# A change to a kernel

A Trainium2 kernel in Tile. Each change is traced through the code before it is run; then its result is given, and at the end why.

## The inputs

From the reference program:

~~~python
D_MODEL = 1024
BATCH = 1
SEQ = 256
DEPTH = 2
N_EVEN = (DEPTH + 1) // 2
N_ODD = DEPTH // 2
MLSTM_HEADS = 4
MLSTM_HEAD_DIM = 128
MLSTM_W = MLSTM_HEADS * MLSTM_HEAD_DIM
MLSTM_CHUNK = 128
CONV_K = 4
NSA_HEADS = 8
NSA_GROUPS = 2
NSA_HPG = NSA_HEADS // NSA_GROUPS
NSA_HEAD_DIM = 64
NSA_W = NSA_HEADS * NSA_HEAD_DIM
NSA_KV_W = NSA_GROUPS * NSA_HEAD_DIM
CMP_LEN = 32
CMP_STRIDE = 16
CMP_HIDDEN = 128
SEL_BLOCK = 64
SEL_TOPK = 16
WINDOW = 512
Q_BLOCK = 128
ROPE_THETA = 500000.0
ROPE_DIM = NSA_HEAD_DIM // 4
EVEN_MIX_W = MLSTM_W + NSA_W
MLSTM_SPLITS = (MLSTM_W,) * 5 + (MLSTM_HEADS, MLSTM_HEADS)
NSA_SPLITS = (NSA_W,) + (NSA_KV_W,) * 6 + (3 * NSA_HEADS, NSA_W)
MLSTM_COLS = sum(MLSTM_SPLITS)
NSA_COLS = sum(NSA_SPLITS)
EVEN_IN_COLS = MLSTM_COLS + NSA_COLS
HGRN_HEADS = 8
HGRN_HEAD_DIM = 128
HGRN_W = HGRN_HEADS * HGRN_HEAD_DIM
HGRN_CHUNK = 64
ODD_IN_COLS = 4 * HGRN_W
EPS = 1e-6
NEG = -1e30
N_MIXERS = 3
POOL_WINDOWS = (2, 4, 8, 16)
SGU_CHUNK = 128
def setup_inputs(seed=0):
    out = dict(first_inputs(seed))
    for name, value in second_inputs(seed + 1).items():
        if name != "x":
            out[name + "_2"] = value
    return out
def setup_inputs(seed=0):
    import zlib
    import numpy as np
    out = dict(_drawn_inputs(seed))
    spreads = {}
    factors = {'norm_w': 2.876,
     'mlstm_conv_b': 22.182,
     'mlstm_head_norm': 8.0,
     'nsa_q_norm': 8.0,
     'nsa_k_norm': 8.0,
     'cmp_k_pos': 8.0,
     'cmp_v_pos': 3.764,
     'hgrn_head_norm': 20.189,
     'sgu_ln_g_2': 38.056,
     'sgu_ln_b_2': 200.0,
     'sgu_b_s_2': 26.128,
     'od_b_in': 4.008,
     'ada_b_2': 8.0,
     'norm_mix_g_2': 5.767,
     'norm_mlp_g_2': 8.0,
     'pool_w_2': 2.799,
     'pool_scale_2': 8.0}
    for name, (base, spread) in spreads.items():
        noise = np.random.default_rng([zlib.crc32(name.encode()), seed]).standard_normal(out[name].shape)
        drawn = base * np.exp(spread * noise) if base else spread * noise
        out[name] = __import__('jax').numpy.asarray(drawn.astype(out[name].dtype))
    for name, factor in factors.items():
        out[name] = (out[name] * factor).astype(out[name].dtype)
    return out
~~~

## The kernel

This version passes the check below. Parts that the changes do not touch are left out, as marked.

~~~python
from contextlib import ExitStack
import concourse.bass as bass
import concourse.tile as tile
import numpy as np
from concourse import mybir
from concourse._compat import with_exitstack
F32 = mybir.dt.float32
F32R = mybir.dt.float32r
BF16 = mybir.dt.bfloat16
U32 = mybir.dt.uint32
AF = mybir.ActivationFunctionType
ALU = mybir.AluOpType
AX = mybir.AxisListType
PSUM = bass.MemoryType.PSUM
D = 1024
T = 256
KT = 8
DFF = 4096
EPS = 1e-6
NEG = -1e30
EV_TILES = [
    "kc", "vc", "ks", "kw", "nq0", "nq1", "nq2", "nq3", "G", "sv0", "sv1",
# ... lines 23 to 25 left out
LEVELS = (0, 1, 2, 4, 8, 16, 32, 64, 128)
class _Columns:
    def __init__(self, *parts):
        self.at, n = {}, 0
        for name, width in parts:
            self.at[name] = (n, width)
            n += width
        self.n = n
    def of(self, tile_, name):
        a, w = self.at[name]
        return tile_[:, a : a + w]
PRM = _Columns(
    ("ev_b", 35), ("f_bias", 1), ("conv_w", 32), ("conv_b", 8),
    ("m_norm", 4), ("q_norm", 1), ("k_norm", 3), ("ck_pos", 16), ("cv_pos", 16),
    ("od_b", 24), ("lb", 16), ("h_norm", 8), ("ada_b", 96), ("mix_g", 16),
    ("mlp_g", 16), ("pool_s", 8), ("final_g", 8),
    ("ln_g", 8), ("ln_b", 8),
)
CST = _Columns(
    ("ident", 128), ("blk", 128), ("perm", 128), ("cos", 256), ("sin", 256),
    ("mneg", 128), ("nneg", 128), ("cneg", 32), ("valid", 2),
)
CS2 = _Columns(("lvl", 192), ("band", 1536), ("triu", 128))
ROWS = {"v": (0, 512), "sv": (512, 256), "iv": (768, 1024), "b_s": (1792, 1024), "c": (2816, 1024)}
@with_exitstack
def tile_kernel(ctx: ExitStack, tc: tile.TileContext, io: dict, out: bass.AP):
    nc = tc.nc
    V, S, G, PE = nc.vector, nc.scalar, nc.gpsimd, nc.tensor
    count = [0]
    def mk(pool, shape, dtype=F32, tag=None, bufs=None):
        count[0] += 1
        kw = {} if bufs is None else {"bufs": bufs}
        return pool.tile(list(shape), dtype, tag=tag or f"t{count[0]}", name=f"{tag or 't'}_{count[0]}", **kw)
    base = ctx.enter_context(tc.tile_pool(name="base", bufs=1))
    wpool = ctx.enter_context(tc.tile_pool(name="wpool", bufs=1))
    psg = ctx.enter_context(tc.tile_pool(name="psg", bufs=3, space=PSUM))
    psm = ctx.enter_context(tc.tile_pool(name="psm", bufs=2, space=PSUM))
    psa = ctx.enter_context(tc.tile_pool(name="psa", bufs=1, space=PSUM))
    def gbank():
        return mk(psg, [128, 512], F32, "g")
    banks = [0]
    def mbank(i=None):
        if i is None:
            banks[0] ^= 1
            i = banks[0]
        return mk(psm, [128, 512], F32, f"m{i}")
    def after(ins, befores):
        dep = mybir.DependencyInfo(mybir.DependencyClass.NoSync, mybir.DependencyReason.DATA)
        for b in befores:
            tc.add_manual_dep(ins.ins, b.ins.name, dep, reason="order")
        return ins
    cst = mk(base, [128, CST.n], F32, "cst")
    prm = mk(base, [128, PRM.n], F32, "prm")
    norm_w = mk(base, [128, 16], F32, "norm_w")
    xT = mk(base, [128, KT, T], F32, "xT")
    nc.scalar.dma_start(norm_w, io["norm_w"])
    def load_x(k):
        nc.sync.dma_start(xT[:, k : k + 2, :], io["xT"][k // 2].rearrange("p (k t) -> p k t", k=2))
    def P(name, i=None, n=1):
        a, w = PRM.at[name]
        return prm[:, a : a + w] if i is None else prm[:, a + i : a + i + n]
    def C(name):
        return CST.of(cst, name)
    cs2 = mk(base, [128, 192], F32, "cs2")
    lvl = cs2[:, 0:192].rearrange("p (l j) -> p l j", l=6)
    ident = C("ident")
    eps = mk(base, [128, 1], F32, "eps")
    G.memset(eps, EPS)
    lneps = mk(base, [128, 1], F32, "lneps")
    G.memset(lneps, 1e-5)
    ones = mk(base, [128, 128], F32, "ones")
    G.memset(ones, 1.0)
    def warm(n):
        ps = mbank()
        for _ in range(n):
            PE.matmul(ps[:, 0:128], ones, ones, start=True, stop=True)
    ident_bf = mk(base, [128, 128], BF16, "identbf")
    def load_constants():
        nc.sync.dma_start(cst, io["cst"])
        nc.sync.dma_start(cs2, io["cs2"][:, 0:192])
        V.tensor_copy(ident_bf, ident)
    def bcast_rows(pool, name):
        a, n = ROWS[name]
        t = mk(pool, [128, n], F32, f"row_{name}")
        src = io["rows"]
        nc.sync.dma_start(t, bass.AP(tensor=src.tensor, offset=src.offset + a, ap=[[0, 128], [1, n]]))
        return t
    lead = [0]
    def load_raw(src, n=2048):
        raw = mk(wpool, [128, 2048], F32, "raw", bufs=3)
        nc.sync.dma_start(raw[:, :n], src)
        return raw
    def split_w(raw, piece, halves=False):
        hi = mk(wpool, [128, 1024], F32R, "whi", bufs=4)
        lo = mk(wpool, [128, 1024], F32R, "wlo", bufs=4)
        r = raw[:, piece * 1024 : (piece + 1) * 1024]
        with tc.high_priority(offset=lead[0]):
            for c in [slice(0, 1024)] if not halves else [slice(0, 512), slice(512, 1024)]:
                S.copy(hi[:, c], r[:, c])
                V.tensor_sub(lo[:, c], r[:, c], hi[:, c])
        return hi, lo
    class Weights:
        def __init__(self, src):
            self.src, self.raw, self.split = src, {}, {}
        def first(self, c0, c1, src):
            if not self.raw:
                self.raw[0] = mk(wpool, [128, 2048], F32, "raw", bufs=3)
            nc.scalar.dma_start(self.raw[0][:, c0:c1], src)
        def ahead(self, i, n):
            self.split = {i: self.piece(i, n, True)}
        def piece(self, i, n, halves=False):
            if i in self.split:
                return self.split.pop(i)
            c = i // 2
            if c not in self.raw:
                self.raw = {c: load_raw(self.src(c))}
            hi, lo = split_w(self.raw[c], i % 2, halves)
            return [w.rearrange("p (k n) -> p k n", n=n) for w in (hi, lo)]
    def tile_T(ps, w, i, pair):
        wh, wl = w.piece(i, 128)
        mm_T(ps, lambda k: wh[:, k, :], lambda k: wl[:, k, :], pair.hi, pair.lo, range(KT))
    def tiles_tok(w, i, pair, n, evict):
        ps = [gbank()[:, :n] for _ in range(2)]
        m = 1024 // n
        for part in range(KT // m):
            wh, wl = w.piece(i + part, n)
            for tb in range(2):
                ts_ = slice(tb * 128, tb * 128 + 128)
                for j in range(m):
                    k = part * m + j
# ... lines 156 to 161 left out
    def split(hi, lo, full):
        S.copy(hi, full)
        V.tensor_sub(lo, full, hi)
    def mm_T(ps, wh, wl, ah, al, ks, first=True, last=True):
        for i, k in enumerate(ks):
            st = first and i == 0
            sp = last and i == len(ks) - 1
            PE.matmul(ps, wh(k), ah(k), start=st, stop=False)
            PE.matmul(ps, wh(k), al(k), start=False, stop=False)
            PE.matmul(ps, wl(k), ah(k), start=False, stop=sp)
    act = ctx.enter_context(tc.tile_pool(name="act", bufs=4))
    tmp = ctx.enter_context(tc.tile_pool(name="tmp", bufs=2))
    class Pair:
        def __init__(self, extra=0, pool=act):
            self.w, self.parts, self.pool = T + extra, {}, pool
        def part(self, p):
            if p not in self.parts:
                self.parts[p] = [mk(self.pool, [128, 4, T + 2], F32R, t)[:, :, : self.w] for t in ("ahi", "alo")]
            return self.parts[p]
        def hi(self, k):
            return self.part(k // 4)[0][:, k % 4, :]
        def lo(self, k):
            return self.part(k // 4)[1][:, k % 4, :]
        def put(self, k, full):
            split(self.hi(k), self.lo(k), full)
    def rstd_from(ps, scale, r):
        tab[0].activation(r, ps, AF.Ln, bias=eps, scale=scale)
        tab[0].activation(r, r, AF.Exp, scale=-0.5)
    tab = [None]
    class Norm:
        def __init__(self, gain=None, shift=None, two=True):
            self.gain, self.acc, self.ps, self.pair = gain, None, None, None
            if gain is not None:
                self.pair = Pair(0 if shift is None else 2)
            self.shift, self.two = shift, two
        def feed(self, k, i=None):
            self.operand(k)
            self.square(k, i)
# ... lines 200 to 228 left out
        def column(self):
            pt = mbank()
            for tb in range(2):
                PE.transpose(pt[:, tb * 128 : tb * 128 + 128], self.r[:, tb * 128 : tb * 128 + 128], ident)
            c = mk(base, [128, 2], F32, "rcol", bufs=2)
            V.tensor_copy(c, pt[:, 0:256].rearrange("p (b n) -> p b n", b=2)[:, :, 0])
            return c
        def scaled(self, ps):
            t = mk(tmp, [128, T], F32, "nt", bufs=3)
            V.tensor_tensor(t, ps[:, :T], self.r, op=ALU.mult)
            return t
    def out_proj(src, pair, evict, side=0, every=1):
        w = Weights(lambda c: src[c])
        for n in range(8):
            if every and n % every == 0:
                step(side)
            ps = gbank()[:, :T]
            tile_T(ps, w, n, pair)
            evict(n, ps)
    def add_x(norm):
        def f(n, ps):
            V.tensor_tensor(xT[:, n, :], xT[:, n, :], ps, op=ALU.add)
            norm.feed(n)
        return f
    def scaled_add(gate, norm=None):
        def f(n, ps, i=None):
            V.scalar_tensor_tensor(xT[:, n, :], ps, gate[:, n : n + 1], xT[:, n, :], op0=ALU.mult, op1=ALU.add)
            if norm is not None:
                norm.feed(n, i)
        return f
# ... lines 259 to 274 left out
    PACE = ((0, 30), (256, 36), (512, 60), (640, 66), (704, 66), (960, 72))
    def pace(tiles):
        u = done[1]
        done[1] += tiles
        for (u0, s0), (u1, s1) in zip(PACE, PACE[1:]):
            if u0 <= u < u1:
                while done[0] * (u1 - u0) < s0 * (u1 - u0) + (s1 - s0) * (u - u0):
                    step(12)
    def step(upto):
        if done[0] < 6 * upto:
            done[0] += 1
            with tc.high_priority(offset=-50):
                next(side[0])
    def finish(upto):
        while done[0] < 6 * upto:
            step(upto)
    class Table:
        def __init__(self, name, last=None):
            load = tc.keep_in_program_order(S.preload_act_table_set(name))
            self.load = after(load, last.uses if last else [])
            self.uses = [self.load]
        def activation(self, *a, **kw):
            ins = after(S.activation(*a, **kw), [self.load])
            self.uses.append(ins)
            return ins
    GELU = "gelu_and_others"
    EXP_TANH = "exp_and_others"
    EXP_LN, SIG, SILU = "natural_log_exp_and_others", "sigmoid_and_others", "silu_and_others"
    def even_layer(norm, nxt, w):
        with ExitStack() as es:
            ev = es.enter_context(tc.tile_pool(name="ev", bufs=1))
            et = es.enter_context(tc.tile_pool(name="et", bufs=2))
# ... lines 307 to 318 left out
            def tanh(out_, in_, **kw):
                tab[0].activation(out_, in_, AF.Tanh, **kw)
# ... lines 321 to 377 left out
            def run(it, n=1):
                for _ in range(n):
                    next(it)
                    if early:
                        step(2)
            nout = mk(ev, [128, 4, T], F32, "nout")
            mout = mk(ev, [128, 4, T], F32, "num")
            early = []
            columns(EV_TILES[:6])
# ... lines 387 to 394 left out
            columns(EV_TILES[6:11])
            ns = nsa(ev, et, nqk, sv, gsb, cpair, nout)
            ml = mlstm(ev, et, qk, v, gsb, mout, tanh)
            run(ns)
            run(ml)
            tab[0] = Table(EXP_TANH, tab[0])
            th = mk(wpool, [128, 1024], F32, "araw", bufs=2)
            tanh(th, crow, scale=0.5)
            V.scalar_tensor_tensor(crow, th, 1.0, crow, op0=ALU.add, op1=ALU.mult)
            V.tensor_scalar(crow, crow, 0.5, None, op0=ALU.mult)
# ... lines 405 to 425 left out
    def mlstm(ev, et, qk, v, gsb, num, tanh):
        H = 4
        mneg_bf = mk(ev, [128, 128], BF16, "mnegbf")
        V.tensor_copy(mneg_bf, C("mneg"))
        u = mk(et, [4, T], F32, "w1", bufs=4)
        f = gsb[32:36, :]
        S.activation(u, f, AF.Abs)
        tab[0].activation(u, u, AF.Exp, scale=-1.0)
        tab[0].activation(u, u, AF.Ln, bias=1.0)
        V.scalar_tensor_tensor(u, f, 0.0, u, op0=ALU.min, op1=ALU.subtract)
        bc = mk(ev, [4, T], F32, "bcum")
        V.tensor_tensor_scan(bc, u, u, 0.0, ALU.add, ALU.bypass)
        a = gsb[0:4, :]
        V.tensor_tensor(a, a, bc, op=ALU.subtract)
        mr = mk(ev, [4, T], F32, "mrow")
        V.tensor_tensor_scan(mr, a, a, 0.0, ALU.max, ALU.bypass)
        V.scalar_tensor_tensor(bc, bc, -1.0, mr, op0=ALU.mult, op1=ALU.subtract)
        V.tensor_scalar(bc, bc, 41.0, None, op0=ALU.min)
        V.tensor_scalar(mr, mr, -1.0, None, op0=ALU.mult)
        rows = mk(ev, [128, 640], F32R, "rows")
        G.memset(rows.bitcast(U32), 0)
        for c, r in ((slice(0, 256), mr), (slice(256, 384), mr[:, 128:256]), (slice(384, 640), bc)):
            S.copy(rows[0:4, c], r)
            V.tensor_sub(rows[32:36, c], r, rows[0:4, c])
        two = mk(ev, [128, H], F32R, "two")
        V.tensor_tensor(two, ident[:, 0:4], ident[:, 32:36], op=ALU.add)
        acol = mk(ev, [128, 2, H], F32, "acol")
        pt = mbank(1)
        for sb in range(2):
            PE.transpose(pt[:, sb * H : sb * H + H], a[:, sb * 128 : sb * 128 + 128], ident[0:4, 0:4])
        V.tensor_copy(acol, pt[:, : 2 * H].rearrange("p (s h) -> p s h", s=2))
        yield
        t4 = mk(ev, [128, H, T], F32, "cpt4")
        for h in range(H):
            for x in (qk[:, h, :], qk[:, 4 + h, :]):
                th = mk(et, [128, T], F32, "w1", bufs=4)
                tanh(th, x, scale=0.5)
                V.scalar_tensor_tensor(x, th, 1.0, x, op0=ALU.add, op1=ALU.mult)
            sel = two[:, h : h + 1].to_broadcast([128, 128])
            pb = mbank(1)
            PE.matmul(pb[:, 0:384], sel, rows[:, 0:384], start=True, stop=False, skip_group_check=True)
            diag = pb.rearrange("p (s t) -> p s t", s=2)[:, :, 0:128]
            PE.matmul(diag, ident_bf, mneg_bf[:, None, :].to_broadcast([128, 2, 128]), start=False, stop=True, skip_group_check=True)
            e = mk(et, [128, 384], F32, "mE")
            S.activation(e[:, 0:256], pb[:, 0:256], AF.Exp, bias=acol[:, 0, h : h + 1])
            S.activation(e[:, 256:384], pb[:, 256:384], AF.Exp, bias=acol[:, 1, h : h + 1])
            ps = mbank(1)
            kT, qT = qk[:, 4 + h, :], qk[:, h, :]
            PE.matmul(ps[:, 0:256], kT[:, 0:128], qT, start=True, stop=True)
            PE.matmul(ps[:, 256:384], kT[:, 128:256], qT[:, 128:256], start=True, stop=True)
            p = e
            V.scalar_tensor_tensor(p, ps[:, 0:384], 0.25 * 128.0 ** -0.5, e, op0=ALU.mult, op1=ALU.mult)
            po = mbank(1)
            hs = slice(h * 128, h * 128 + 128)
            PE.matmul(po[:, 0:256], v[:, 0, hs], p[:, 0:256], start=True, stop=False)
            PE.matmul(po[:, 128:256], v[:, 1, hs], p[:, 256:384], start=False, stop=True)
            PE.matmul(po[:, 256:512], ones, p[:, 0:256], start=True, stop=False)
            PE.matmul(po[:, 384:512], ones, p[:, 256:384], start=False, stop=True)
            pm = mbank(1)
            PE.matmul(pm[:, 0:T], sel, rows[:, 384:640], start=True, stop=True)
            e2 = mk(et, [128, T], F32, "w1", bufs=4)
            S.activation(e2, pm[:, 0:T], AF.Exp, scale=2.0)
            d2 = mk(et, [128, T], F32, "w1", bufs=4)
            S.activation(d2, po[:, 256:512], AF.Square)
            V.tensor_tensor(d2, e2, d2, op=ALU.max)
            S.copy(num[:, h, :], po[:, 0:256])
            sq = mk(et, [128, T], F32, "w1", bufs=4)
            S.activation(sq, po[:, 0:256], AF.Square, scale=128.0 ** -0.5)
            pn = mbank(1)
            PE.matmul(pn[:, 0:T], ones, sq, start=True, stop=True)
            V.scalar_tensor_tensor(t4[:, h, :], d2, EPS, pn[:, 0:T], op0=ALU.mult, op1=ALU.add)
            yield
        tab[0].activation(t4, t4, AF.Ln)
        tab[0].activation(t4, t4, AF.Exp, scale=-0.5)
        for h in range(H):
            V.scalar_tensor_tensor(num[:, h, :], num[:, h, :], P("m_norm", h), t4[:, h, :], op0=ALU.mult, op1=ALU.mult)
        yield
    def nsa(ev, et, nqk, sv, gsb, cpair, nout):
        nneg_bf = mk(ev, [128, 128], BF16, "nnegbf")
        V.tensor_copy(nneg_bf, C("nneg"))
        cneg_bf = mk(ev, [128, 2, 16], BF16, "cnegbf")
        V.tensor_copy(cneg_bf, C("cneg").rearrange("p (b n) -> p b n", b=2))
        blk, perm = C("blk"), C("perm")
        def norm_rope(x, n, gains, cosv, sinv, w):
            sq = mk(ev, [128, n, w], F32, "A", bufs=2)
            S.activation(sq, x, AF.Square)
            r = mk(ev, [128, n, w], F32, "A", bufs=2)
            step = max(1, 512 // w)
            for i in range(0, n, step):
                m = min(step, n - i)
                ps = mbank(0)
                PE.matmul(ps[:, : m * w], blk, sq[:, i : i + m, :].rearrange("p a b -> p (a b)"), start=True, stop=True)
                tab[0].activation(r[:, i : i + m, :].rearrange("p a b -> p (a b)"), ps[:, : m * w], AF.Ln, bias=eps, scale=1.0 / 64)
            S.activation(r, r, AF.Exp, scale=-0.5)
            for i in range(n):
                V.scalar_tensor_tensor(x[:, i, :], x[:, i, :], gains(i), r[:, i, :], op0=ALU.mult, op1=ALU.mult)
            for i in range(0, n, step):
                m = min(step, n - i)
                ps = mbank(0)
                PE.matmul(ps[:, : m * w], perm, x[:, i : i + m, :].rearrange("p a b -> p (a b)"), start=True, stop=True)
                V.tensor_tensor(sq[:, i : i + m, :], ps[:, : m * w].rearrange("p (a b) -> p a b", b=w),
                                sinv[:, None, :].to_broadcast([128, m, w]), op=ALU.mult)
            V.tensor_tensor(x, x, cosv[:, None, :].to_broadcast([128, n, w]), op=ALU.mult)
            V.tensor_tensor(x, x, sq, op=ALU.add)
        hid = mk(ev, [128, 2, 2, 16], F32, "hid")
        psh = mbank()
        for c, nm in enumerate(("ck", "cv")):
            w1 = load_raw(io[nm + "_w1"])
            X = mk(et, [128, 16, 2, 16], F32, "cX", bufs=1)
            G.memset(X, 0.0)
            for g in range(2):
                pos = P(nm + "_pos")
                for hf in range(2):
                    p0 = 64 * hf
                    b1 = cpair[p0 : p0 + 64, c, g, 1:2]
                    vw = bass.AP(tensor=b1.tensor, offset=b1.offset, ap=[list(b1.ap[0]), [2, 16], [16, 15]])
                    V.tensor_tensor(X[p0 : p0 + 64, :, g, 0:15], vw, pos[p0 : p0 + 64, :, None].to_broadcast([64, 16, 15]), op=ALU.add)
            for i in range(16):
                p0 = 32 * (i % 4)
                PE.matmul(psh[p0 : p0 + 32, c * 128 : c * 128 + 128], X[:, i, :, :].rearrange("p g n -> p (g n)"), w1[:, i * 128 : (i + 1) * 128],
                          start=i < 4, stop=i > 11, tile_position=(0, p0))
        hp4 = mk(et, [128, 256], F32, "w1", bufs=4)
        S.copy(hp4, psh[:, 0:256])
        psh = mbank()
        for c in range(2):
            PE.matmul(psh[:, c * 32 : c * 32 + 32], hp4[:, c * 128 : c * 128 + 128], lvl[:, 0, :], start=True, stop=True)
# ... lines 552 to 554 left out
        V.tensor_tensor(u_, x_, x_, op=ALU.mult)
        V.tensor_scalar(u_, u_, 0.044715, 1.0, op0=ALU.mult, op1=ALU.add)
        V.tensor_tensor(u_, u_, x_, op=ALU.mult)
        V.tensor_scalar(u_, u_, -50.0, None, op0=ALU.max)
        S.activation(u_, u_, AF.Exp, scale=-2.0 * (2.0 / np.pi) ** 0.5)
        V.tensor_scalar(u_, u_, 1.0, None, op0=ALU.add)
        V.reciprocal(u_, u_)
        V.tensor_tensor(hid.rearrange("p c g n -> p (c g n)"), x_, u_, op=ALU.mult)
        qg = mk(ev, [128, 1], F32, "qgain")
        S.mul(qg, P("q_norm"), 0.125)
        gains = lambda i: qg if i < 4 else P("k_norm", i - 3)
        for i0, m in ((4, 2), (0, 4)):
            norm_rope(nqk[:, i0 : i0 + m, :], m, lambda i: gains(i0 + i), C("cos"), C("sin"), T)
        kblk = mk(ev, [128, 2, 2, T], F32, "kblk")
        G.memset(kblk, 0.0)
        for g in range(2):
            S.copy(kblk[64 * g : 64 * g + 64, g, :, :], nqk[64 * g : 64 * g + 64, 4:6, :])
        w2 = mk(ev, [128, 128], F32, "cw2")
        nc.sync.dma_start(w2, io["c_w2"])
        kcmp = mk(ev, [128, 1, 15], F32, "kcmp")
        ps = mbank(0)
        for g in range(2):
            PE.matmul(ps[64 * g : 64 * g + 64, 0:15], w2[:, 0:64], hid[:, 0, g, 0:15], start=True, stop=True)
        V.tensor_copy(kcmp[:, 0, :], ps[:, 0:15])
        norm_rope(kcmp, 1, lambda i: P("k_norm", 0), C("cos")[:, 31:256:16], C("sin")[:, 31:256:16], 15)
        kcb = mk(ev, [128, 2, 15], F32, "kcb")
        G.memset(kcb, 0.0)
        for g in range(2):
            S.copy(kcb[64 * g : 64 * g + 64, g, :], kcmp[64 * g : 64 * g + 64, 0, :])
        hid4 = mk(et, [128, 2, 4, 32], F32, "w1", bufs=4)
        G.memset(hid4, 0.0)
        V.tensor_copy(hid4[:, :, :, 0:16], hid[:, 1, :, None, :].to_broadcast([128, 2, 4, 16]))
        vcp = mk(ev, [128, 2, 4, 64], F32, "vcp")
        G.memset(vcp, 0.0)
        ps = mbank(0)
        for g in range(2):
            PE.matmul(ps[:, g * 64 : g * 64 + 64], hid4[:, g, :, :].rearrange("p r n -> p (r n)"), w2[:, 64:128], start=True, stop=True)
        for r in range(4):
            S.copy(vcp[32 * r : 32 * r + 32, :, r, :], ps[32 * r : 32 * r + 32, 0:128].rearrange("p (g e) -> p g e", g=2))
        gtok = mk(ev, [128, 2, 24], F32, "gtok")
        pt = mbank(0)
        for tb in range(2):
            PE.transpose(pt[:, tb * 128 : tb * 128 + 128], gsb[:, tb * 128 : tb * 128 + 128], ident)
        V.tensor_scalar(gtok, pt[:, 0:256].rearrange("p (b n) -> p b n", b=2)[:, :, 64:88], -80.0, None, op0=ALU.max)
        S.activation(gtok, gtok, AF.Exp, scale=-1.0)
        V.tensor_scalar(gtok, gtok, 1.0, None, op0=ALU.add)
        V.reciprocal(gtok, gtok)
        valid = C("valid")
        for tb in range(2):
            gc = gtok[:, tb, :].rearrange("p (h b) -> p h b", b=3)[:, :, 0]
            V.tensor_scalar(gc, gc, valid[:, tb : tb + 1], None, op0=ALU.mult)
        yield
        for qb in range(2):
            n = 128 * (qb + 1)
            qs = slice(qb * 128, qb * 128 + 128)
            nmx = mk(et, [128, 4, 2, 2], F32, "nnmx")
            sm = mk(et, [128, 4, 2, 2], F32, "nsm")
            mxc = mk(et, [128, 8], F32, "nmxc")
            smc = mk(et, [128, 8], F32, "nsmc")
            gate = gtok[:, qb, :].rearrange("p (g j b) -> p j g b", g=2, b=3)
            pc = mbank(0)
            pcv = pc[:, 0:128].rearrange("p (h n) -> p h n", h=8)[:, :, 0:15]
            PE.matmul(pcv, ident_bf, cneg_bf[:, qb, None, 0:15].to_broadcast([128, 8, 15]), start=True, stop=False, skip_group_check=True)
            for j in range(4):
                PE.matmul(pcv[:, j::4, :], nqk[:, j, qs], kcb, start=False, stop=True, skip_group_check=True)
            V.tensor_reduce(mxc, pcv, axis=AX.X, op=ALU.max)
            ec = mk(et, [128, 2, 4, 32], F32, "nEc")
            G.memset(ec, 0.0)
            ecv = ec.rearrange("p g r n -> p (g r) n")[:, :, 0:15]
            V.tensor_tensor(ecv, pcv, mxc[:, :, None].to_broadcast([128, 8, 15]), op=ALU.subtract)
            S.activation(ecv, ecv, AF.Exp)
            V.tensor_reduce(smc, ecv, axis=AX.X, op=ALU.add)
            V.reciprocal(smc, smc)
            V.tensor_tensor(smc.rearrange("p (g j) -> p j g", g=2), smc.rearrange("p (g j) -> p j g", g=2), gate[:, :, :, 0], op=ALU.mult)
            V.tensor_tensor(ecv, ecv, smc[:, :, None].to_broadcast([128, 8, 15]), op=ALU.mult)
            pt = mbank(0)
            for g in range(2):
                PE.transpose(pt[:, g * 128 : g * 128 + 128], ec[:, g, :, :].rearrange("p r n -> p (r n)"), ident)
            ptc = mk(et, [128, 2, 128], F32, "nPtc")
            S.copy(ptc, pt[:, 0:256].rearrange("p (g q) -> p g q", g=2))
            po = mk(psa, [128, 512], F32, "long")
            pov = po.rearrange("p (j q) -> p j q", j=4)
            for j in range(4):
                E = mk(ev, [128, 2, 2, n], F32, "A", bufs=2)
                for g in range(2):
                    ps = mbank(0)
                    pv = ps[:, 0 : 2 * n].rearrange("p (b n) -> p b n", b=2)
                    PE.matmul(pv, nqk[:, j, qs], kblk[:, g, :, 0:n], start=True, stop=False)
                    PE.matmul(pv[:, :, n - 128 : n], ident_bf, nneg_bf[:, None, :].to_broadcast([128, 2, 128]), start=False, stop=True)
                    V.tensor_reduce(nmx[:, j, g, :], pv, axis=AX.X, op=ALU.max, negate=True)
                    for b in range(2):
                        S.activation(E[:, g, b, :], pv[:, b, :], AF.Exp, bias=nmx[:, j, g, b : b + 1],
                                     accum_out=sm[:, j, g, b : b + 1])
                V.reciprocal(sm[:, j], sm[:, j])
                V.tensor_tensor(sm[:, j], sm[:, j], gate[:, j, :, 1:3], op=ALU.mult)
                for g in range(2):
                    for b in range(2):
                        x, r = E[:, g, b, :], sm[:, j, g, b : b + 1]
                        if g:
                            V.tensor_scalar(x, x, r, None, op0=ALU.mult)
                        else:
                            S.mul(x, x, r)
                    pt = mbank(0)
                    nb = qb + 1
                    for b in range(2):
                        for i in range(nb):
                            o = (b * nb + i) * 128
                            PE.transpose(pt[:, o : o + 128], E[:, g, b, i * 128 : i * 128 + 128], ident)
                    pT = mk(et, [128, 2, nb, 128], F32, "nPT")
                    S.copy(pT.rearrange("p b i q -> p (b i q)"), pt[:, 0 : 2 * n])
                    dst = pov[64 * g : 64 * g + 64, j, :]
                    for b in range(2):
                        for i in range(nb):
                            vv = sv[:, i, b * 128 + 64 * g : b * 128 + 64 * g + 64]
                            PE.matmul(dst, vv, pT[:, b, i, :], start=b == 0 and i == 0, stop=False, skip_group_check=True)
                    PE.matmul(dst, vcp[:, g, j, :], ptc[:, g, :], start=False, stop=True, skip_group_check=True)
                if j < 3:
                    yield
            S.copy(nout[:, :, qs], pov)
            yield
    def hgrn_layer(norm, nxt):
        with ExitStack() as es:
            hp = es.enter_context(tc.tile_pool(name="hp", bufs=1))
            ht = es.enter_context(tc.tile_pool(name="ht", bufs=2))
            lg = P("lb").rearrange("p (r k) -> p r k", r=2)
            lb = mk(hp, [128, 8], F32, "lb")
            omlb = mk(hp, [128, 8], F32, "omlb")
            e = mk(hp, [128, 2, 8], F32, "lbe")
            V.tensor_tensor(lb, lg[:, 0, :], lg[:, 1, :], op=ALU.max)
            V.tensor_tensor(e, lg, lb[:, None, :].to_broadcast([128, 2, 8]), op=ALU.subtract)
            S.activation(e, e, AF.Exp)
            V.tensor_tensor(omlb, e[:, 0, :], e[:, 1, :], op=ALU.add)
            V.reciprocal(omlb, omlb)
            V.tensor_tensor(lb, e[:, 0, :], omlb, op=ALU.mult)
            V.tensor_tensor(omlb, e[:, 1, :], omlb, op=ALU.mult)
            V.tensor_scalar(omlb, lb, -1.0, 1.0, op0=ALU.mult, op1=ALU.add)
            nb = mk(hp, [128, 8], F32, "nfb")
            V.tensor_scalar(nb, P("od_b", 0, 8), -1.0, None, op0=ALU.mult)
            row_iv = bcast_rows(hp, "iv")
            pair = norm.pair
            y = Pair()
            rcol = norm.column()
            tot = mk(hp, [128, 8, T], F32, "hf")
# ... lines 698 to 702 left out
            def col(part, h, fn):
                ps = gbank()[:, :T]
                if part == 3 or h < 4:
                    step(5)
                tile_T(ps, w, part * 8 + h, pair)
                fn(h, ps)
            def ev_f(h, ps):
                t = norm.scaled(ps)
                tab[0].activation(tot[:, h, :], t, AF.Sigmoid, bias=P("od_b", h))
                tab[0].activation(kk[:, h, :], t, AF.Sigmoid, bias=nb[:, h : h + 1], scale=-1.0)
                S.activation(tot[:, h, :], tot[:, h, :], AF.Identity, scale=omlb[:, h : h + 1], bias=lb[:, h : h + 1])
                S.mul(kk[:, h, :], kk[:, h, :], omlb[:, h : h + 1])
            def silu(out, t, b):
                tab[0].activation(out, t, AF.Silu, bias=b)
            def ev_q(h, ps):
                silu(qq[:, h, :], norm.scaled(ps), P("od_b", 8 + h))
            def ev_z(h, ps):
                silu(z[:, h, :], norm.scaled(ps), P("od_b", 16 + h))
                S.mul(z[:, h, :], z[:, h, :], P("h_norm", h))
            def iv_cols(h0):
                step(5)
                step(5)
                c0 = h0 * 128
                tiles_tok(w, 8 + h0, pair, 512, lambda tb, ps: V.scalar_tensor_tensor(
                    iv[:, tb, c0 : c0 + 512], ps, rcol[:, tb : tb + 1], row_iv[:, c0 : c0 + 512], op0=ALU.mult, op1=ALU.add))
            def levels(h0, AT):
                hs = slice(h0, h0 + 4)
                G.memset(AT, 0.0)
                diag = AT.rearrange("p h (x j) -> p h x j", j=128)[:, :, 0::2, :]
                AC = mk(ht, [128, 8, 32], F32, "hAC")
                q4, k4, f4 = [a[:, hs, :].rearrange("p h t -> p (h t)") for a in (qq, kk, tot)]
                def pair_mm(out, p0, s0, j0, n):
                    PE.matmul(out, k4[:, s0 : s0 + n], q4[:, j0 : j0 + n], start=True, stop=True, tile_position=(0, p0))
                tt = f4
                for li, L in enumerate(LEVELS):
                    yield
                    ps = mbank()
                    if L <= 16:
                        pv = ps[:, 0:256].rearrange("p (a j) -> p a j", a=8)
                        for a in range(8):
                            for b in range(4):
                                p0 = 32 * b
                                pair_mm(pv[p0 : p0 + 32, a, :], p0, a * 128 + p0, a * 128 + p0, 32)
                        mask = lvl[:, li, None, :].to_broadcast([128, 8, 32])
                        if L == 0:
                            V.tensor_tensor(AC, pv, mask, op=ALU.mult)
                        else:
                            V.copy_predicated(AC, mask.bitcast(U32), pv)
                        if L == 16:
                            for b in range(4):
                                p = slice(32 * b, 32 * b + 32)
                                (S.copy if b % 2 else V.tensor_copy)(diag[p, :, :, p], AC[p].rearrange("p (h c) j -> p h c j", c=2))
                    elif L == 32:
                        pv = ps[:, 0:256].rearrange("p (a j) -> p a j", a=8)
                        for a in range(8):
                            for p0 in (0, 64):
                                pair_mm(pv[p0 : p0 + 32, a, :], p0, a * 128 + p0, a * 128 + p0 + 32, 32)
                        for p0 in (0, 64):
                            p = slice(p0, p0 + 32)
                            S.copy(diag[p, :, :, p0 + 32 : p0 + 64], pv[p].rearrange("p (h c) j -> p h c j", c=2))
                    elif L == 64:
                        pv = ps[0:64].rearrange("p (a j) -> p a j", a=8)
                        for a in range(8):
                            pair_mm(pv[:, a, :], 0, a * 128, a * 128 + 64, 64)
                        S.copy(diag[0:64, :, :, 64:128], pv.rearrange("p (h c) j -> p h c j", c=2))
                    else:
                        pv = ps.rearrange("p (h j) -> p h j", h=4)
                        for i in range(4):
                            pair_mm(pv[:, i, :], 0, i * 256, i * 256 + 128, 128)
                        S.copy(AT[:, :, 128:256], pv)
                        break
                    if L == 0:
# ... lines 775 to 782 left out
                    if L < 64:
                        tt = mk(ht, [128, 512], F32, "htot")[:, 0:nb]
                        V.tensor_tensor(tt, tv[:, :, 0], tv[:, :, 1], op=ALU.mult)
            def values(h0, AT):
                for i0 in (0, 2):
                    sq = mk(ht, [128, 512], F32, "hsq")
                    for i in (i0, i0 + 1):
                        h = h0 + i
                        po = mbank()[:, :T]
                        PE.matmul(po, iv[:, 0, h * 128 : h * 128 + 128], AT[:, i, 0:256], start=True, stop=False)
                        PE.matmul(po[:, 128:256], iv[:, 1, h * 128 : h * 128 + 128], AT[:, i, 256:384], start=False, stop=True)
                        c = (i - i0) * T
                        S.activation(sq[:, c : c + T], po, AF.Square)
                        V.tensor_tensor(z[:, h, :], z[:, h, :], po, op=ALU.mult)
                    ps = mbank()
                    PE.matmul(ps, ones, sq, start=True, stop=True)
                    tab[0].activation(sq, ps, AF.Ln, bias=eps, scale=1.0 / 128)
                    tab[0].activation(sq, sq, AF.Exp, scale=-0.5)
                    for i in (i0, i0 + 1):
                        c, zh = (i - i0) * T, z[:, h0 + i, :]
                        V.tensor_tensor(zh, zh, sq[:, c : c + T], op=ALU.mult)
                        y.put(h0 + i, zh)
            def f_q(h0):
                tab[0] = Table(SIG, tab[0])
                for h in range(h0, h0 + 4):
                    yield col(0, h, ev_f)
                tab[0] = Table(SILU, tab[0])
                for h in range(h0, h0 + 4):
                    yield col(2, h, ev_q)
# ... lines 812 to 826 left out
    def pool_layer(band, mod, norm, nxt):
        with ExitStack() as es:
            pp = es.enter_context(tc.tile_pool(name="pp", bufs=1))
# ... lines 830 to 870 left out
    def mlp(layer, mod, norm, nxt):
        with ExitStack() as es:
            mp = es.enter_context(tc.tile_pool(name="mp", bufs=1))
# ... lines 874 to 920 left out
    def sgu_consts(sp):
        triu = mk(sp, [128, 128], F32, "triu")
        nc.scalar.dma_start(triu, CS2.of(io["cs2"], "triu"))
        ws = mk(sp, [128, 8, 128], F32, "ws")
        nc.scalar.dma_start(ws, io["sgu_w_s"])
        row_s = bcast_rows(sp, "b_s").rearrange("p (h t) -> p h t", h=8)
        return triu, ws, row_s
    def sgu_prepare(triu, ws, row_s):
        V.tensor_tensor(ws, ws, triu[:, None, :].to_broadcast([128, 8, 128]), op=ALU.mult)
        for h in range(0, 8, 4):
            ps = mbank()
            PE.matmul(ps, ones, ws[:, h : h + 4, :].rearrange("p h t -> p (h t)"), start=True, stop=True)
            for i in range(h, h + 4):
                V.scalar_tensor_tensor(row_s[:, i, :], ps[:, (i - h) * 128 : (i - h + 1) * 128], P("ln_b", i), row_s[:, i, :], op0=ALU.mult, op1=ALU.add)
    def sgu_layer(consts, mod, gains, norm, nxt):
        with ExitStack() as es:
            sp = es.enter_context(tc.tile_pool(name="sp", bufs=1))
            st_ = es.enter_context(tc.tile_pool(name="st", bufs=2))
# ... lines 939 to 941 left out
            w = Weights(lambda c: io["sgu_w_in"][c])
            def gelu_tile(dst, n):
                pace(8)
                ps = gbank()[:, : norm.pair.w]
                tile_T(ps, w, n, norm.pair)
                t = norm.scaled(ps)
                b = mk(tmp, [128, 1], F32, "nb", bufs=3)
                V.tensor_copy(b, ps[:, T : T + 1])
                tab[0].activation(dst, t, AF.Gelu, bias=b)
# ... lines 951 to 1009 left out
    with ExitStack() as es:
        bp = es.enter_context(tc.tile_pool(name="bp", bufs=1))
# ... lines 1012 to 1018 left out
    consts = sgu_consts(ctx.enter_context(tc.tile_pool(name="sc", bufs=1)))
# ... lines 1020 to 1087 left out
def _take(a, cols):
    cols = np.asarray(cols)
    got = np.take(a, np.maximum(cols, 0), axis=-1)
    got[..., cols < 0] = 0
    return got
def _pieces(w, k, n):
    K, N = w.shape
    a = w.reshape(K // (128 * k), k, 128, N // n, n).transpose(3, 0, 2, 1, 4)
    return a.reshape(-1, 128, k * n)
def _paired(*pieces):
    p = np.concatenate(pieces)
    return np.ascontiguousarray(p.reshape(-1, 2, 128, 1024).transpose(0, 2, 1, 3)).reshape(-1, 128, 2048)
# ... lines 1100 to 1104 left out
    tiles = _ev_columns()
    tok = ("v0", "v1", "v2", "v3", "sv0", "sv1")
    w, ps = g["ev_w_in"][0], []
# ... lines 1108 to 1129 left out
    for nm, src in (("ck", "cmp_k"), ("cv", "cmp_v")):
        a[nm + "_w1"] = np.ascontiguousarray(g[src + "_w1"][0].reshape(16, 128, 128).transpose(1, 0, 2)).reshape(128, 2048)
    a["c_w2"] = np.concatenate([g["cmp_k_w2"][0], g["cmp_v_w2"][0]], 1)
    def per_part(v):
        v = np.asarray(v).reshape(-1, 128)
        return v.T
# ... lines 1136 to 1171 left out
def kernel(**inputs):
# ... lines 1173 to 1177 left out
    for name, a in packed.items():
        arrays[f"in_{name}_dram"] = a
        io[name] = nc.dram_tensor(f"in_{name}_dram", a.shape, mybir.dt.from_np(a.dtype), kind="ExternalInput").ap()
    out = nc.dram_tensor("out_0_dram", (128, KT, T), F32, kind="ExternalOutput").ap()
# ... lines 1182 to 1187 left out
~~~

## The check

Each version is built for the chip and then run in the instruction-level simulator with its race detector on. The run must end, and the outputs must be finite and agree with the reference within bounds. A version can fail by a data race, a semaphore race, a deadlock, NaN or inf, wrong values, a read of memory that it has not written, or a refusal by the build. The simulator fills memory that was never written with NaN and refuses most reads of bytes that still belong to an earlier tile. Tile gives a tile its slot at its first write; tiles of one tag take their slots in the order in which the code first writes them, while other ready work may be reordered; a deadlock over slots is found when the kernel is built. The race detector takes semaphore waits and drains, with what follows from them, as order. Queue order serves between TensorE's matmuls and transposes, except in the row-tile case below; on another engine it does not order a compute instruction's write after an earlier compute instruction's read, whatever the distance. It also counts as data races, when nothing orders them, two engines on one PSUM bank and 32-partition quadrant, reads included; two matmuls from different row tiles of one tiling mode into one bank and quadrant; and two Pool instructions in which different Q7 cores both read or both write the same 16 partitions, the cores being counted from each operand's start partition. A wait on an engine's compute instruction covers its earlier compute instructions. Most reads of SBUF or PSUM bytes last written under another tensor's name are refused, padding included.

## Change 1, to the kernel above

~~~diff
--- before.py
+++ after.py
@@ -59,16 +59,16 @@
     base = ctx.enter_context(tc.tile_pool(name="base", bufs=1))
     wpool = ctx.enter_context(tc.tile_pool(name="wpool", bufs=1))
     psg = ctx.enter_context(tc.tile_pool(name="psg", bufs=3, space=PSUM))
-    psm = ctx.enter_context(tc.tile_pool(name="psm", bufs=2, space=PSUM))
+    psm = ctx.enter_context(tc.tile_pool(name="psm", bufs=3, space=PSUM))
     psa = ctx.enter_context(tc.tile_pool(name="psa", bufs=1, space=PSUM))
     def gbank():
         return mk(psg, [128, 512], F32, "g")
     banks = [0]
     def mbank(i=None):
         if i is None:
-            banks[0] ^= 1
-            i = banks[0]
-        return mk(psm, [128, 512], F32, f"m{i}")
+            banks[0] = (banks[0] + 1) % 4
+            i = int(banks[0] == 3)
+        return mk(psm, [128, 512], F32, f"m{i}", bufs=1 if i else 3)
     def after(ins, befores):
         dep = mybir.DependencyInfo(mybir.DependencyClass.NoSync, mybir.DependencyReason.DATA)
         for b in befores:
@@ -604,49 +604,61 @@
             gc = gtok[:, tb, :].rearrange("p (h b) -> p h b", b=3)[:, :, 0]
             V.tensor_scalar(gc, gc, valid[:, tb : tb + 1], None, op0=ALU.mult)
         yield
-        for qb in range(2):
-            n = 128 * (qb + 1)
-            qs = slice(qb * 128, qb * 128 + 128)
-            nmx = mk(et, [128, 4, 2, 2], F32, "nnmx")
-            sm = mk(et, [128, 4, 2, 2], F32, "nsm")
-            mxc = mk(et, [128, 8], F32, "nmxc")
-            smc = mk(et, [128, 8], F32, "nsmc")
-            gate = gtok[:, qb, :].rearrange("p (g j b) -> p j g b", g=2, b=3)
-            pc = mbank(0)
-            pcv = pc[:, 0:128].rearrange("p (h n) -> p h n", h=8)[:, :, 0:15]
-            PE.matmul(pcv, ident_bf, cneg_bf[:, qb, None, 0:15].to_broadcast([128, 8, 15]), start=True, stop=False, skip_group_check=True)
-            for j in range(4):
-                PE.matmul(pcv[:, j::4, :], nqk[:, j, qs], kcb, start=False, stop=True, skip_group_check=True)
-            V.tensor_reduce(mxc, pcv, axis=AX.X, op=ALU.max)
-            ec = mk(et, [128, 2, 4, 32], F32, "nEc")
-            G.memset(ec, 0.0)
-            ecv = ec.rearrange("p g r n -> p (g r) n")[:, :, 0:15]
-            V.tensor_tensor(ecv, pcv, mxc[:, :, None].to_broadcast([128, 8, 15]), op=ALU.subtract)
-            S.activation(ecv, ecv, AF.Exp)
-            V.tensor_reduce(smc, ecv, axis=AX.X, op=ALU.add)
-            V.reciprocal(smc, smc)
-            V.tensor_tensor(smc.rearrange("p (g j) -> p j g", g=2), smc.rearrange("p (g j) -> p j g", g=2), gate[:, :, :, 0], op=ALU.mult)
-            V.tensor_tensor(ecv, ecv, smc[:, :, None].to_broadcast([128, 8, 15]), op=ALU.mult)
-            pt = mbank(0)
-            for g in range(2):
-                PE.transpose(pt[:, g * 128 : g * 128 + 128], ec[:, g, :, :].rearrange("p r n -> p (r n)"), ident)
-            ptc = mk(et, [128, 2, 128], F32, "nPtc")
-            S.copy(ptc, pt[:, 0:256].rearrange("p (g q) -> p g q", g=2))
-            po = mk(psa, [128, 512], F32, "long")
-            pov = po.rearrange("p (j q) -> p j q", j=4)
-            for j in range(4):
-                E = mk(ev, [128, 2, 2, n], F32, "A", bufs=2)
-                for g in range(2):
+        class Half:
+            def __init__(self, qb):
+                self.qb, self.n, self.qs = qb, 128 * (qb + 1), slice(qb * 128, qb * 128 + 128)
+                self.nmx = mk(et, [128, 4, 2, 2], F32, "nnmx")
+                self.sm = mk(et, [128, 4, 2, 2], F32, "nsm")
+                self.gate = gtok[:, qb, :].rearrange("p (g j b) -> p j g b", g=2, b=3)
+                self.E = {}
+            def compressed(self):
+                qb, qs, gate = self.qb, self.qs, self.gate
+                mxc = mk(et, [128, 8], F32, "nmxc")
+                smc = mk(et, [128, 8], F32, "nsmc")
+                pc = mbank(0)
+                pcv = pc[:, 0:128].rearrange("p (h n) -> p h n", h=8)[:, :, 0:15]
+                PE.matmul(pcv, ident_bf, cneg_bf[:, qb, None, 0:15].to_broadcast([128, 8, 15]), start=True, stop=False, skip_group_check=True)
+                for j in range(4):
+                    PE.matmul(pcv[:, j::4, :], nqk[:, j, qs], kcb, start=False, stop=True, skip_group_check=True)
+                V.tensor_reduce(mxc, pcv, axis=AX.X, op=ALU.max)
+                ec = mk(et, [128, 2, 4, 32], F32, "nEc")
+                G.memset(ec, 0.0)
+                ecv = ec.rearrange("p g r n -> p (g r) n")[:, :, 0:15]
+                V.tensor_tensor(ecv, pcv, mxc[:, :, None].to_broadcast([128, 8, 15]), op=ALU.subtract)
+                S.activation(ecv, ecv, AF.Exp)
+                V.tensor_reduce(smc, ecv, axis=AX.X, op=ALU.add)
+                V.reciprocal(smc, smc)
+                V.tensor_tensor(smc.rearrange("p (g j) -> p j g", g=2), smc.rearrange("p (g j) -> p j g", g=2), gate[:, :, :, 0], op=ALU.mult)
+                V.tensor_tensor(ecv, ecv, smc[:, :, None].to_broadcast([128, 8, 15]), op=ALU.mult)
+                self.ec = ec
+            def scores(self, j):
+                n, qs = self.n, self.qs
+                E = self.E[j] = mk(ev, [128, 2, 2, n], F32, "A", bufs=2)
+                m = 2 if n == 128 else 1
+                for g in range(0, 2, m):
                     ps = mbank(0)
-                    pv = ps[:, 0 : 2 * n].rearrange("p (b n) -> p b n", b=2)
-                    PE.matmul(pv, nqk[:, j, qs], kblk[:, g, :, 0:n], start=True, stop=False)
-                    PE.matmul(pv[:, :, n - 128 : n], ident_bf, nneg_bf[:, None, :].to_broadcast([128, 2, 128]), start=False, stop=True)
-                    V.tensor_reduce(nmx[:, j, g, :], pv, axis=AX.X, op=ALU.max, negate=True)
-                    for b in range(2):
-                        S.activation(E[:, g, b, :], pv[:, b, :], AF.Exp, bias=nmx[:, j, g, b : b + 1],
-                                     accum_out=sm[:, j, g, b : b + 1])
+                    pv = ps.rearrange("p (b n) -> p b n", n=n)
+                    PE.matmul(pv, nqk[:, j, qs], kblk[:, g : g + m, :, 0:n].rearrange("p g b n -> p (g b) n"), start=True, stop=False)
+                    PE.matmul(pv[:, :, n - 128 : n], ident_bf, nneg_bf[:, None, :].to_broadcast([128, 2 * m, 128]), start=False, stop=True)
+                    gb = slice(2 * g, 2 * g + 2 * m)
+                    nm, sm = [a[:, j].rearrange("p g b -> p (g b)") for a in (self.nmx, self.sm)]
+                    V.tensor_reduce(nm[:, gb], pv, axis=AX.X, op=ALU.max, negate=True)
+                    e = E.rearrange("p g b n -> p (g b) n")
+                    for i in range(2 * m):
+                        c = 2 * g + i
+                        S.activation(e[:, c, :], pv[:, i, :], AF.Exp, bias=nm[:, c : c + 1], accum_out=sm[:, c : c + 1])
+            def values(self, j):
+                n, sm, nb, E = self.n, self.sm, self.qb + 1, self.E.pop(j)
+                if j == 0:
+                    pt = mbank(0)
+                    for g in range(2):
+                        PE.transpose(pt[:, g * 128 : g * 128 + 128], self.ec[:, g, :, :].rearrange("p r n -> p (r n)"), ident)
+                    self.ptc = mk(et, [128, 2, 128], F32, "nPtc")
+                    S.copy(self.ptc, pt[:, 0:256].rearrange("p (g q) -> p g q", g=2))
+                    self.po = mk(psa, [128, 512], F32, "long")
+                pov = self.po.rearrange("p (j q) -> p j q", j=4)
                 V.reciprocal(sm[:, j], sm[:, j])
-                V.tensor_tensor(sm[:, j], sm[:, j], gate[:, j, :, 1:3], op=ALU.mult)
+                V.tensor_tensor(sm[:, j], sm[:, j], self.gate[:, j, :, 1:3], op=ALU.mult)
                 for g in range(2):
                     for b in range(2):
                         x, r = E[:, g, b, :], sm[:, j, g, b : b + 1]
@@ -654,23 +666,33 @@
                             V.tensor_scalar(x, x, r, None, op0=ALU.mult)
                         else:
                             S.mul(x, x, r)
+                pTs, m = [], 2 if n == 128 else 1
+                for g in range(0, 2, m):
                     pt = mbank(0)
-                    nb = qb + 1
-                    for b in range(2):
-                        for i in range(nb):
-                            o = (b * nb + i) * 128
-                            PE.transpose(pt[:, o : o + 128], E[:, g, b, i * 128 : i * 128 + 128], ident)
-                    pT = mk(et, [128, 2, nb, 128], F32, "nPT")
-                    S.copy(pT.rearrange("p b i q -> p (b i q)"), pt[:, 0 : 2 * n])
+                    x = E[:, g : g + m].rearrange("p g b (i s) -> p (g b i) s", s=128)
+                    for i in range(4):
+                        PE.transpose(pt[:, i * 128 : i * 128 + 128], x[:, i, :], ident)
+                    pT = mk(et, [128, m, 2, nb, 128], F32, "nPT")
+                    S.copy(pT.rearrange("p g b i q -> p (g b i q)"), pt)
+                    pTs += [pT[:, i] for i in range(m)]
+                for g in range(2):
                     dst = pov[64 * g : 64 * g + 64, j, :]
                     for b in range(2):
                         for i in range(nb):
                             vv = sv[:, i, b * 128 + 64 * g : b * 128 + 64 * g + 64]
-                            PE.matmul(dst, vv, pT[:, b, i, :], start=b == 0 and i == 0, stop=False, skip_group_check=True)
-                    PE.matmul(dst, vcp[:, g, j, :], ptc[:, g, :], start=False, stop=True, skip_group_check=True)
-                if j < 3:
-                    yield
-            S.copy(nout[:, :, qs], pov)
+                            PE.matmul(dst, vv, pTs[g][:, b, i, :], start=b == 0 and i == 0, stop=False, skip_group_check=True)
+                    PE.matmul(dst, vcp[:, g, j, :], self.ptc[:, g, :], start=False, stop=True, skip_group_check=True)
+                if j == 3:
+                    S.copy(nout[:, :, self.qs], pov)
+        yield
+        halves = [Half(0), Half(1)]
+        todo = [(h, j) for h in halves for j in range(4)]
+        for i, (h, j) in enumerate(todo):
+            for h2, j2 in todo[: 2] if i == 0 else todo[i + 1 : i + 2]:
+                if j2 == 0:
+                    h2.compressed()
+                h2.scores(j2)
+            h.values(j)
             yield
     def hgrn_layer(norm, nxt):
         with ExitStack() as es:
~~~

### Trace

1. The diff, hunk by hunk.
- Pool `psm`: default `bufs` goes from 2 to 3.
- `mbank`: a counter modulo 4 replaces the toggle. Unnumbered calls give m0, m0, m1, m0 from the start. Tag `m0` gets 3 slots and tag `m1` gets 1; each had 2.
- First part of the attention loop in `nsa`: it becomes a class `Half` holding `nnmx`, `nsm`, `gate` and a dict `E`. `compressed` covers `nmxc`, `nsmc`, `nEc` and one m0 bank. `scores` covers tag `A` and m0 banks. At n = 128 both groups share one bank.
- Second part: `values` covers the transpose of `ec`, `nPtc`, `long`, the scaling, `nPT`, the value matmuls and the copy to `nout`. `nPT` is now `[128, m, 2, nb, 128]`.
- Driver: one extra `yield`, then a loop over eight (half, j) pairs with the scores one pair ahead.

2. PSUM space. `psg` has one tag `g` with 3 slots of `[128, 512]` F32, which is 3 banks. `psm` has `m0` 3 and `m1` 1, which is 4 banks. `psa` has `long` with 1. The total is 8 of 8 banks. The old sum was 3 + 2 + 2 + 1 = 8. It fits.

3. Tag `A`, two slots. Does running the scores ahead need a third? At i = 0, `todo[: 2]` gives scores (0,0) and (0,1), so E0 and E1 take both slots, and `h.values(j)` then reads E0 for the last time in its transposes. At i = 1, scores (0,2) needs E0's slot. Everything that reads E0 came earlier in the code, and none of it waits for E2. At i = 3, `todo[4:5]` is (half 1, 0): `compressed()` and then `scores(0)` take the slot of E(0,2), released by `values(2)` at i = 2. At i = 7, `todo[8:9]` is empty and `values(3)` reads the last E. Two slots are enough. The largest E is 2·2·256 = 1024 floats per partition, the same as the `[128, 4, 256]` tiles of `norm_rope`.

4. The other tags of the halves. `nnmx` and `nsm` have two slots in `et` and two tiles, one per half. `nEc`: half 1's is written at i = 3, while half 0's was last read at i = 0. `nPtc`: half 1's is written at i = 4, in the second slot. `long` has one slot. Half 1's first value matmul at i = 4 follows `S.copy(nout[:, :, self.qs], pov)` of i = 3, which depends on nothing later. `nPT` at half 1 has two tiles per `values`, each 1·2·2·128 = 512 floats, and both are read by that call's matmuls; the next call reuses them. At half 0 there is one tile of 2·2·1·128 = 512 floats. SBUF does not grow.

5. Shapes. At n = 128, m = 2, `pv` is `[128, 4, 128]` over 512 columns, one bank. The operand `kblk[:, 0:2, :, 0:128]` has g stride 512 and b stride 256, so (g b) merges to four steps of 256. The mask matmul broadcasts to `2 * m` = 4 rows. At n = 256, m = 1, `pv` is `[128, 2, 256]`, and the mask falls on columns 128 to 255 of each. `nm[:, gb]` selects 0:4, or 0:2 and 2:4. In `values`, (g b i) is 2·2·1 = 4 or 1·2·2 = 4 transposes. `pTs[g][:, b, i, :]` matches that order. These indices agree with the old ones.

6. Accumulation bits in `long`. Each (g, j) starts on 64 partitions and clears the bits of two quadrants over the whole bank. Each group ends with its `vcp` matmul before the next one on the same quadrants starts, so no open group is cleared; the Trainium skill's PSUM page says that only bits are cleared, not data. The finished columns stay.

7. Tag `m1` with one slot. The main numbered user is `mlstm`, which the diff does not touch. Start: `pt = mbank(1)` is read by the copy into `acol` and then free. Head 0:
- `pb = mbank(1)` takes the slot. Its readers are the two Exp activations into `e`. They wait on nothing later.
- `ps = mbank(1)` takes the slot after them. Its one reader is the `scalar_tensor_tensor` into `p`.
- `po = mbank(1)` takes it next and is filled by four matmuls.
- `pm = mbank(1)`, with first write `PE.matmul(pm[:, 0:T], sel, rows[:, 384:640], ...)`, needs the slot before `po` has been read at all in code order.
With two slots `pm` took the slot of `ps`. With one it must wait for the release of `po`.

8. Can `po` be released first by reordering? Its readers are `S.activation(d2, po[:, 256:512], AF.Square)`, `S.copy(num[:, h, :], po[:, 0:256])` and `S.activation(sq, po[:, 0:256], AF.Square, ...)`. By data, none needs `pm`, and the scheduler may run ready work ahead. The copy to `num` can go. The other two write new tiles: `d2 = mk(et, [128, T], F32, "w1", bufs=4)`, and `sq` with the same tag. Just before them stands `e2 = mk(et, [128, T], F32, "w1", bufs=4)`, whose first write is `S.activation(e2, pm[:, 0:T], AF.Exp, scale=2.0)`. Tiles of one tag are first written in code order, so `d2` may not be first written before `e2`.

9. The cycle: the first write of `e2` needs the `pm` matmul. That matmul needs the only m1 slot, still held by `po`. `po` is released only after the read that writes `d2`. The first write of `d2` comes after the first write of `e2`. More `w1` slots would not alter this, since it is the order and not their number that blocks. The `sq` read closes the same ring again. It occurs in head 0 on every schedule, because both the tag of `pm` and the tag of `e2` are fixed.

10. Remaining users of `mbank()`. In the HGRN `values`, `po` is read by the Square and by the product with `z`. The Square writes `sq`, and neither reader needs a later bank, so any rotation works. In `nsa`, `psh` is copied to `hp4` before the second `psh` is written. In `column`, the tile is read at once. How the left-out `square` and related lines hold their bank is not visible.

11. The extra `yield` makes ten in `nsa`, where there were 1 + 2·4 = 9. Whether the caller drains the generator or counts its steps is in left-out lines (even_layer). A fixed count could leave the last `values(3)` out. That stays open and would be met only after a successful build.

12. Weighing. The attention rewrite closes on slots, shapes and accumulation. The single m1 slot against `po` and `pm` live together, with `w1` fixing `e2` before `d2`, is a ring that no schedule breaks. It would be found while the kernel is built, ahead of anything that the extra `yield` could do. The forecast is a deadlock over slots.

Verdict before the run: it deadlocks (chance of passing: 5 in 100).

### Result

The version deadlocked.

~~~text
DeadlockException: Deadlock detected!
Tile m1_229_1294 (needed by I-1295, InstMatmult from kernel.py::485) is waiting for a slot of tag 'm1' of pool 'psm' (bufs=1); all of that tag's slots are held by m1_228_1289.
Tile nt_342_1850 (needed by I-1851, InstTensorTensor from kernel.py::238) is waiting for a slot of tag 'nt' of pool 'tmp' (bufs=3); all of that tag's slots are held by nt_325_1738, nt_331_1776, nt_336_1812.
Tile g_366_2007 (needed by I-2012, InstMatmult from kernel.py::169) is waiting for a slot of tag 'g' of pool 'psg' (bufs=3); all of that tag's slots are held by g_338_1819, g_353_1921, g_360_1964.
Tile whi_392_2174 (needed by I-2176, InstTensorCopy from kernel.py::124) is waiting for a slot of tag 'whi' of pool 'wpool' (bufs=4); all of that tag's slots are held by whi_367_2008, whi_373_2051, whi_380_2097, whi_386_2133.
Tile raw_441_2448 (needed by I-2449, InstDMACopy from kernel.py::116) is waiting for a slot of tag 'raw' of pool 'wpool' (bufs=3); all of that tag's slots are held by raw_391_2172, raw_402_2250, raw_414_2327.
If the tiles on a line above must be live at the same time, raise bufs= for their tag or give some of them another tag.
  line 1204, in kernel: with tile.TileContext(nc) as tc:
~~~

## Trying a fix

Steps 7 to 9 found it: m1_229 is pm, refused by bufs=1 while m1_228, po, holds the slot. Finishing pm and e2 before po keeps the new bank split. Step 11's extra yield is mended too: a caller counting nine steps would skip the last values(3).

~~~diff
--- before.py
+++ after.py
@@ -476,4 +476,8 @@
             p = e
             V.scalar_tensor_tensor(p, ps[:, 0:384], 0.25 * 128.0 ** -0.5, e, op0=ALU.mult, op1=ALU.mult)
+            pm = mbank(1)
+            PE.matmul(pm[:, 0:T], sel, rows[:, 384:640], start=True, stop=True)
+            e2 = mk(et, [128, T], F32, "w1", bufs=4)
+            S.activation(e2, pm[:, 0:T], AF.Exp, scale=2.0)
             po = mbank(1)
             hs = slice(h * 128, h * 128 + 128)
@@ -482,8 +486,4 @@
             PE.matmul(po[:, 256:512], ones, p[:, 0:256], start=True, stop=False)
             PE.matmul(po[:, 384:512], ones, p[:, 256:384], start=False, stop=True)
-            pm = mbank(1)
-            PE.matmul(pm[:, 0:T], sel, rows[:, 384:640], start=True, stop=True)
-            e2 = mk(et, [128, T], F32, "w1", bufs=4)
-            S.activation(e2, pm[:, 0:T], AF.Exp, scale=2.0)
             d2 = mk(et, [128, T], F32, "w1", bufs=4)
             S.activation(d2, po[:, 256:512], AF.Square)
@@ -685,5 +685,4 @@
                 if j == 3:
                     S.copy(nout[:, :, self.qs], pov)
-        yield
         halves = [Half(0), Half(1)]
         todo = [(h, j) for h in halves for j in range(4)]
~~~

Each m1 tile of a head now has all its reads before the next one's first write: pb, ps, pm, po, pn. The w1 order e2, d2, sq is unchanged, and PSUM stays at 8 banks. Nine yields suit a counted or a draining caller. The main risk is a left-out user of mbank() that holds m1 while another m1 tile is needed; it would show as a second slot deadlock. Chance of passing: 82 in 100.

The patched version passed the check.

The pass confirms that the slot ring is gone and that nothing left in the patched version fails the check; the patched version was not run on a chip. The patch cures the fault for the check and keeps the 3 and 1 split, giving up only the order of `pm` after `po` and the extra `yield`. The `yield` hunk was not run alone, and the need for it rests on a guess at left-out lines.

## Why change 1 failed

The rule that decides is the check's own: Tile gives a tile its slot at its first write, and tiles of one tag are first written in code order. The two readers of `po` that first write `d2` and `sq` could therefore not be moved ahead of the first write of `e2` by the scheduler, although no data from `pm` or `e2` held them back. Before the change, the second `m1` slot let `pm` take the slot of `ps`. The lines on `nt`, `g`, `whi` and `raw` are most likely work piled up behind the ring.

On a chip. The build stops while the instructions are being ordered, so no program exists and nothing reaches a chip.

The trace in hindsight. Steps 7 to 9 decided it, and they hold. For the check, the pass closes the slot questions of steps 3 and 4 and the shapes of step 5. Step 11's count holds too: ten yields against nine. Whether the tenth does harm rests on left-out lines; the patched version removes it, and a version with only the `m1` ring cured was not run. Step 10 left the unprinted users of `mbank()` open, and the patched version clears them for the check.

To carry over. When a change cuts a tag to one slot, find each place where the next tile of that tag is written before the last one is fully read. Check whether any remaining reader of the last one waits on the new tile, for example by data or because it first writes a tile of another tag that comes after one depending on the new tile.
